# A change to a kernel

A Trainium2 kernel in raw Bass. Each change is traced through the code before it is run; then its result is given, and at the end why.

## The inputs

From the reference program:

~~~python
D_MODEL = 1024
BATCH = 1
SEQ = 512
DEPTH = 2
MLA_HEADS = 8
MLA_NOPE = 64
MLA_ROPE = 32
MLA_V = 64
MLA_Q_RANK = 256
MLA_KV_RANK = 128
ROPE_BASE = 10000.0
Q_BLOCK = 128
POS_MAX_OFFSET = 4096
MLSTM_HEADS = 4
MLSTM_DH = 64
MLSTM_CHUNK = 64
M_INIT = -1e30
SSD_HEADS = 4
SSD_HEADDIM = 64
SSD_GROUPS = 2
SSD_HPG = SSD_HEADS // SSD_GROUPS
SSD_STATE = 128
SSD_CONV = 5
SSD_CHUNK = 128
MLA_OUT = MLA_HEADS * MLA_V
MLSTM_W = MLSTM_HEADS * MLSTM_DH
SSD_INNER = SSD_HEADS * SSD_HEADDIM
MIX_WIDTH = MLA_OUT + MLSTM_W + SSD_INNER
SSD_CONV_DIM = SSD_INNER + 2 * SSD_GROUPS * SSD_STATE
IN_SIZES = (MLA_Q_RANK, MLA_KV_RANK, MLA_ROPE,
            MLSTM_W, MLSTM_W, MLSTM_W, MLSTM_W, 4 * MLSTM_HEADS,
            SSD_INNER, SSD_CONV_DIM, 2 * SSD_HEADS)
IN_WIDTH = sum(IN_SIZES)
N_GROUPS = 4
EXPERTS_PER_GROUP = 4
N_EXPERTS = N_GROUPS * EXPERTS_PER_GROUP
TOP_K = 2
D_EXPERT = 256
DEEPNORM_ALPHA = (2 * DEPTH) ** 0.25
DEEPNORM_BETA = (8 * DEPTH) ** -0.25
def setup_inputs(seed=0):
    out = dict(first_inputs(seed))
    for name, value in second_inputs(seed + 1).items():
        if name != "x":
            out[name + "_2"] = value
    return out
def setup_inputs(seed=0):
    import zlib
    import numpy as np
    out = dict(_drawn_inputs(seed))
    spreads = {}
    factors = {'mla_q_norm': 8.0,
     'mla_kv_norm': 8.0,
     'mlstm_norm': 8.0,
     'ssd_conv_b': 5.749,
     'ssd_d': 8.0,
     'ssd_norm': 6.686,
     'router_group_b': 7.279,
     'router_expert_b': 8.0,
     'norm_mix_w_2': 3.586,
     'gdn_norm_w_2': 17.921,
     'lru_conv_b_2': 8.977,
     'lru_gate_a_b_2': 198.424,
     'lru_gate_x_b_2': 53.082,
     'norm_mlp_w_2': 11.393,
     'final_norm_w_2': 22.054}
    for name, (base, spread) in spreads.items():
        noise = np.random.default_rng([zlib.crc32(name.encode()), seed]).standard_normal(out[name].shape)
        drawn = base * np.exp(spread * noise) if base else spread * noise
        out[name] = __import__('jax').numpy.asarray(drawn.astype(out[name].dtype))
    for name, factor in factors.items():
        out[name] = (out[name] * factor).astype(out[name].dtype)
    return out
~~~

## The kernel

This version passes the check below. Parts that the changes do not touch are left out, as marked.

~~~python
import math
from contextlib import ExitStack, contextmanager
import numpy as np
import concourse.bass as bass
from concourse import mybir
F32 = mybir.dt.float32
F32R = mybir.dt.float32r
I32 = mybir.dt.int32
ALU = mybir.AluOpType
ACT = mybir.ActivationFunctionType
AX = mybir.AxisListType
P = 128
S = 512
NT = S // P
D = 1024
KD = D // P
DEPTH = 2
ALPHA = (2 * DEPTH) ** 0.25
NEG = -1e30
HEADS, NOPE, ROPE, VD = 8, 64, 32, 64
SCALE = (NOPE + ROPE) ** -0.5
# ... lines 22 to 28 stand in the diff
TERMS = ((0, 0), (0, 1), (1, 0))
class Chain:
    def __init__(self, eng, sem):
        self.eng, self.sem, self.n = eng, sem, 0
    def __call__(self, ins):
        ins.then_inc(self.sem, 1)
        self.n += 1
        self.eng.wait_ge(self.sem, self.n)
@contextmanager
def stage(nc, name, *names):
    with ExitStack() as ctx:
        sems = [ctx.enter_context(nc.semaphore(n)) for n in names]
        with nc.Block(f"{name}_{nc.next_id()}", no_gpsimd_drain=True) as block:
            yield block, sems
        nums = [s.num for s in sems]
        nc.all_engine_barrier(sems_to_clear=range(min(nums), max(nums) + 1))
def rms_parts(act, link, outs, variances, scales, eps, done):
    for out, var, scale in zip(outs, variances, scales):
        link(act.activation(out, var, ACT.Ln, scale=scale, bias=eps))
    for out in outs:
        act.activation(out, out, ACT.Exp, scale=-0.5).then_inc(done, 1)
# ... lines 50 to 53 left out
def constants(nc, m, consts_dram, pos_dram):
    with stage(nc, "constants", "pool_step", "x_in", "code_in", "aux_in", "pos_in", "dve_step", "angle", "sine", "table", "placed") as (block, sems):
        pool_step, x_in, code_in, aux_in, pos_in, dve_step, angle, sine, table, placed = sems
        @block.sync
        def _(sp):
            sp.dma_start(m.CC[:, :], consts_dram).then_inc(code_in, 16)
            sp.dma_start(m.AUX[:, :], m.d["aux"]).then_inc(aux_in, 16)
            sp.dma_start(m.X[:, :, :], m.x_dram.rearrange("(t p) d -> p t d", p=P)).then_inc(x_in, 16)
            sp.wait_ge(aux_in, 16)
            sp.wait_ge(x_in, 16)
# ... lines 64 to 103 left out
        def _(pe):
            pe.wait_ge(aux_in, 16)
            pe.wait_ge(table, 1)
            pe.matmul(m.ps[0][:, :], m.AUX[64:128, A_PERM:A_PERM + P], m.TAB[64:128, :], start=True, stop=True).then_inc(placed, 1)
        @block.scalar
        def _(act):
            act.dma_start(m.posi[:, :], pos_dram.to_broadcast([P, S])).then_inc(pos_in, 16)
            act.wait_ge(angle, 1)
            act.activation(m.kk[64:128, :], m.ang[64:128, :], ACT.Sin).then_inc(sine, 1)
def transpose_stage(nc, m, XS=None, loads=None, params=None):
    with stage(nc, "transpose_stage", "transposed", "xt_act", "xt_dve", "param_in") as (block, (transposed, xt_act, xt_dve, param_in)):
        @block.sync
        def _(sp):
            if loads:
                loads(sp, (0,))
            if params:
                n = params(sp, param_in)
            if loads:
                loads(sp, (1, 2, 3))
            if params:
                sp.wait_ge(param_in, 16 * n)
        @block.tensor
        def _(pe):
            for k in range(KD):
                for t in range(NT):
                    last = pe.transpose(m.ps[k][:, t * P:(t + 1) * P], m.X[:, t, k * P:(k + 1) * P], m.ident[:, :])
                last.then_inc(transposed, 1)
        @block.scalar
        def _(act):
            chunks = range(KD) if XS else range(0, KD, 2)
            for k in chunks:
                act.wait_ge(transposed, k + 1)
                act.copy(XS[:, 0, k, :] if XS else m.XT[:, k, :], m.ps[k][:, :]).then_inc(xt_act, 1)
            act.wait_ge(xt_act, len(chunks))
        @block.vector
        def _(dve):
            if XS:
                for k in range(KD):
                    dve.wait_ge(xt_act, k + 1)
                    dve.tensor_tensor(XS[:, 1, k, :], m.ps[k][:, :], XS[:, 0, k, :].bitcast(F32), ALU.subtract).then_inc(xt_dve, 1)
                dve.wait_ge(xt_dve, KD)
            else:
                for k in range(1, KD, 2):
                    dve.wait_ge(transposed, k + 1)
                    dve.tensor_copy(m.XT[:, k, :], m.ps[k][:, :]).then_inc(xt_dve, 1)
                dve.wait_ge(xt_dve, KD // 2)
def in_projection(nc, m, layer, mx, a, XS, WS):
    names = ("unit_done", "home", "first_high", "first_low", "w_high", "w_low", "conv_step", "margins", "conv_done", "silu_done", "act_step", "biased", "abs_ready", "log_ready",
             "gate_step", "max_ready", "rows_ready", "cleared", "squares", "mean_log", "inv_rms", "kr_high", "k_high", "q_high", "q_low")
    with stage(nc, "in_projection", *names) as (block, sems):
        (unit_done, home, first_high, first_low, w_high, w_low, conv_step, margins, conv_done, silu_done, act_step, biased, abs_ready, log_ready,
         gate_step, max_ready, rows_ready, cleared, squares, mean_log, inv_rms, kr_high, k_high, q_high, q_low) = sems
# ... lines 156 to 164 left out
        def _(sp):
            for i in range(4, NB):
                sp.wait_ge(w_low, i - 3)
                sp.dma_start(m.raw[:, i % 4, :], m.d["w_in"][bass.ds(layer, 1), i].rearrange("a p n -> p (a n)")).then_inc(m.raw_in[i % 4], 16)
            sp.wait_ge(w_low, NB - 2)
            sp.dma_start(m.w_mla, m.d["w_mla"][bass.ds(layer, 1)].rearrange("a p n -> p (a n)")).then_inc(m.mla_in, 16)
# ... lines 171 to 386 left out
def mla(nc, m, layer, mx, a):
# ... lines 388 to 391 left out
    with stage(nc, "mla", *names) as (block, sems):
# ... lines 393 to 402 left out
        def _(sp):
            sp.dma_start(m.gate_dram, mx.NM[0:GR, :]).then_inc(rows_out, 16)
            sp.wait_ge(rows_out, 16)
            for q in range(2):
                sp.dma_start(m.raw[:, q, :], m.d["w_out"][bass.ds(layer, 1), q].rearrange("a p n -> p (a n)")).then_inc(m.out_in, 16)
        @block.tensor
        def _(pe):
# ... lines 410 to 433 left out
            def turned(i):
# ... lines 435 to 568 left out
def scans(nc, m, mx, g):
# ... lines 570 to 577 left out
    with stage(nc, "scans", *names) as (block, sems):
# ... lines 579 to 592 left out
        def _(sp):
            for s in range(NS):
                if s >= RR:
                    sp.wait_ge(decay, 4 * (s - RR + 1))
                sp.dma_start(g.ROW[:, s % RR, :], m.gate_dram[row_of[s]:row_of[s] + 1, :].to_broadcast([P, S])).then_inc(row_in[s % RR], 16)
# ... lines 598 to 678 left out
        def _(act):
            def number_home(s):
                kind, h, d, b = streams[s]
                act.wait_ge(applied, 4 * s + 4)
                act.copy(g.NB[64 * (h % 2):64 * (h % 2) + 64, h // 2, d, :], m.ps[6 + d][64:128, :]).then_inc(num_home, 1)
            for s, (kind, h, d, b) in enumerate(streams):
                r = row_of[s]
                for j in range(NT):
# ... lines 687 to 693 left out
                    bias = mx.GN[:, 0, j, r:r + 1]
# ... lines 695 to 700 left out
                if s == 13:
                    act.wait_ge(var_done, 2)
                    for c, bank in enumerate((A, B)):
                        act.activation(g.RS[:, c, :], bank[:, :], ACT.Ln, bias=1e-5).then_inc(log_done, 1)
                    act.wait_ge(log_done, 2)
                    for c in range(2):
                        act.activation(g.RS[:, c, :], g.RS[:, c, :], ACT.Exp, scale=-0.5).then_inc(inv_std, 1)
                if s == 14:
                    act.wait_ge(y_sums, 1)
                    act.activation(g.YI[:, 0, :], A[:, :], ACT.Ln, scale=1.0 / P, bias=1e-6).then_inc(y_log, 1)
                    act.wait_ge(y_log, 1)
                    act.activation(g.YI[:, 0, :], g.YI[:, 0, :], ACT.Exp, scale=-0.5).then_inc(y_inv, 1)
            act.wait_ge(y_gated, 2)
            act.activation(g.YQ[:, 1, :], m.XT[:, 7, :], ACT.Square).then_inc(y_squares, 1)
            act.wait_ge(y_sums, 2)
            act.activation(g.YI[:, 1, :], B[:, :], ACT.Ln, scale=1.0 / P, bias=1e-6).then_inc(y_log, 1)
            act.wait_ge(y_log, 2)
            act.activation(g.YI[:, 1, :], g.YI[:, 1, :], ACT.Exp, scale=-0.5).then_inc(y_inv, 1)
        @block.vector
        def _(dve):
# ... lines 721 to 741 left out
            def centre():
                for c, bank in enumerate((A, B)):
                    dve.wait_ge(mean_done, c + 1)
                    dve.tensor_tensor(g.HS[:, c, :], g.HS[:, c, :], bank[:, :], ALU.subtract).then_inc(centred, 1)
# ... lines 746 to 750 left out
            def y_gate(c):
# ... lines 752 to 754 left out
                dve.tensor_tensor(m.XT[:, 6 + c, :], m.XT[:, 6 + c, :], mx.Z[:, c, :], ALU.mult).then_inc(y_gated, 1)
                if c == 0:
                    dve.wait_ge(y_gated, 1)
                    dve.tensor_tensor(g.YQ[:, 0, :], m.XT[:, 6, :], m.XT[:, 6, :], ALU.mult).then_inc(y_squares, 1)
# ... lines 759 to 785 left out
                        elif s == 12:
                            centre()
                        elif s == 13:
                            y_gate(0)
                        elif s == 15:
                            gain()
                            y_norm(0)
            y_gate(1)
# ... lines 794 to 840 stand in the diff
                    dve.wait_ge(tile_done, 2 * t + half + 1)
                    y = m.ps[2 * t + half][:, :]
                    link(dve.scalar_tensor_tensor(out=m.X[:, t, cols], in0=m.X[:, t, cols], scalar=ALPHA, in1=y, op0=ALU.mult, op1=ALU.add))
                    link(dve.bn_stats(ln.ST[:, t, half, :], m.X[:, t, cols]))
                link(dve.bn_aggr(ln.MV[:, t, :], ln.ST[:, t, :, :]))
                dve.sem_inc(var_ready, 1)
                dve.wait_ge(inv_ready, t + 1)
                link(dve.reciprocal(ln.IV[:, t:t + 1], ln.IV[:, t:t + 1]))
                dve.tensor_scalar(ln.SH[:, t:t + 1], ln.MV[:, t, 0:1], ln.IV[:, t:t + 1], -1.0, ALU.mult, ALU.mult).then_inc(shift_ready, 1)
# ... lines 850 to 881 stand in the diff
                sp.dma_start(m.rows_dram[t * P:(t + 1) * P, :], m.X[:, t, :]).then_inc(copied, 16)
            sp.wait_ge(copied, 16 * NT)
        @block.gpsimd
        def _(pool):
# ... lines 886 to 899 stand in the diff
            link = Chain(dve, dve_step)
            def wide(x, n=4):
                return x.rearrange("p (t a) -> p t a", a=1).to_broadcast([P, NT, n])
            def first_max(hot, top, x):
                link(dve.reduce_max(top, x, AX.X))
                link(dve.tensor_tensor(hot, x, wide(top), ALU.is_equal))
                link(dve.tensor_tensor(hot, hot, m.CC[:, 4:8].rearrange("p (a n) -> p a n", a=1).to_broadcast([P, NT, 4]), ALU.mult))
# ... lines 907 to 914 stand in the diff
            for g in range(NGR):
                hot = r.hg[:, :, g:g + 1].to_broadcast([P, NT, 4])
                part = lg[:, :, 4 + 4 * g:8 + 4 * g]
                if g == 0:
                    link(dve.tensor_tensor(r.el[:, :, :], part, hot, ALU.mult))
                else:
                    link(dve.tensor_tensor(r.h2[:, :, :], part, hot, ALU.mult))
# ... lines 922 to 925 left out
            link(dve.tensor_tensor(r.m2[:, :], r.m2[:, :], r.m1[:, :], ALU.subtract))
            dve.sem_inc(exp_in, 1)
# ... lines 928 to 934 left out
            dve.sem_inc(hot_ready, 1)
            link(dve.tensor_tensor(by_group(r.SEC[:, :, :]), every_group(r.h2[:, :, :]), hot_group, ALU.mult))
            link(dve.tensor_copy(r.VAL[:, :, :, 0], m.TOK[:, 0, :].rearrange("p (t a) -> p t a", a=1).to_broadcast([P, NT, NE])))
            link(dve.tensor_tensor(r.VAL[:, :, :, 1], m.TOK[:, 1, :].rearrange("p (t a) -> p t a", a=1).to_broadcast([P, NT, NE]), r.SEC[:, :, :], ALU.add))
            dve.wait_ge(exp_done, 2)
            link(dve.reduce_sum(r.gm[:, :], r.e4[:, :, :], AX.X))
            link(dve.tensor_scalar(r.m1[:, :], r.m2[:, :], 1.0, None, ALU.add))
            link(dve.tensor_tensor(r.gm[:, :], r.gm[:, :], r.m1[:, :], ALU.mult))
            link(dve.reciprocal(r.gm[:, :], r.gm[:, :]))
# ... lines 944 to 952 stand in the diff
                link(dve.tensor_scalar(r.NP[:, 2:3], r.NP[:, 0:1], n, None, ALU.is_gt))
                link(dve.tensor_tensor(r.NP[:, 1:2], r.NP[:, 1:2], r.NP[:, 2:3], ALU.add))
            link(dve.tensor_copy(r.NPI[:, :], r.NP[:, 1:2]))
            dve.wait_ge(rank_done, 1)
            rank = m.ps[2][:, 0:NT * NE].rearrange("p (t e) -> p t e", t=NT)
            link(dve.scalar_tensor_tensor(out=r.POS[:, :, :], in0=r.OH[:, :, :], scalar=-float(CHOSEN), in1=rank, op0=ALU.mult, op1=ALU.add))
            link(dve.tensor_tensor(r.POS[:, 1:NT, :], r.POS[:, 1:NT, :], r.SEC[:, 0:NT - 1, :], ALU.add))
        @block.scalar
        def _(act):
            act.wait_ge(exp_in, 1)
            act.activation(r.e4[:, :, :], r.e4[:, :, :], ACT.Exp).then_inc(exp_done, 1)
            act.activation(r.m2[:, :], r.m2[:, :], ACT.Exp).then_inc(exp_done, 1)
            act.wait_ge(exp_done, 2)
def experts(nc, m, r, layer):
    names = ("hot_row", "table_done", "indexed", "dve_step", "xe_in0", "xe_in1", "ye_out0", "ye_out1", "gu_in0", "gu_in1", "gu_in2", "gu_in3", "dn_in0", "dn_in1", "row_t", "xe_high", "xe_low",
             "w_high", "w_low", "gate_up", "silu_done", "hidden", "ht_done", "ht_high", "ht_low", "down_high", "down_low", "down", "ye_low", "ye_up")
    with stage(nc, "experts", *names) as (block, sems):
        hot_row, table_done, indexed, dve_step, xe_in0, xe_in1, ye_out0, ye_out1, gu_in0, gu_in1, gu_in2, gu_in3, dn_in0, dn_in1, row_t, xe_high, xe_low, \
            w_high, w_low, gate_up, silu_done, hidden, ht_done, ht_high, ht_low, down_high, down_low, down, ye_low, ye_up = sems
# ... lines 972 to 975 left out
        def _(sp):
            def gate_up_in(e):
                if e >= 4:
                    sp.wait_ge(w_low, 2 * (e - 3))
                sp.dma_start(r.GU[e % 4], m.d["w_exp"][bass.ds(layer, 1), e, :, 0:GU].rearrange("a p n -> p (a n)")).then_inc(gu_in[e % 4], 16)
            gate_up_in(0)
            gate_up_in(1)
            for e in range(NE):
                if e >= 2:
                    sp.wait_ge(down_low, 2 * (e - 1))
                sp.dma_start(r.DN[:, e % 2, :], m.d["w_exp"][bass.ds(layer, 1), e, :, GU:].rearrange("a p n -> p (a n)")).then_inc(dn_in[e % 2], 16)
# ... lines 987 to 989 left out
        def _(pool):
# ... lines 991 to 1011 left out
            for b in range(2):
                pool.wait_ge(ye_out[b], 16 * (NE // 2))
            pool.dma_reset(range(xe_in0.num, ye_out1.num + 1))
        @block.tensor
        def _(pe):
# ... lines 1017 to 1024 left out
            def gate_up_of(e):
                if e >= 2:
                    pe.wait_ge(hidden, e - 1)
                for half in range(2):
                    pe.wait_ge(xe_low, 2 * e + half + 1)
                    pe.wait_ge(w_low, 2 * e + half + 1)
# ... lines 1031 to 1083 left out
        def _(act):
            def high(e, half):
                act.wait_ge(gu_in[e % 4], 16 * (e // 4 + 1))
                if e:
                    act.wait_ge(gate_up, 2 * e - 1 + half)
                act.copy(r.WS[:, half, 0, :], r.GU[e % 4][:, half * 4 * S:(half + 1) * 4 * S]).then_inc(w_high, 1)
            def rows_high(e):
                for half in range(2):
# ... lines 1092 to 1094 left out
                    act.copy(r.XS[:, e % 2, 0, 4 * half:4 * half + 4, :].rearrange("p k n -> p (k n)"), m.ps[half][:, :]).then_inc(xe_high, 1)
# ... lines 1096 to 1132 left out
        def _(dve):
            def low(e, half):
                dve.wait_ge(w_high, 2 * e + half + 1)
                dve.tensor_tensor(r.WS[:, half, 1, :], r.GU[e % 4][:, half * 4 * S:(half + 1) * 4 * S], r.WS[:, half, 0, :].bitcast(F32), ALU.subtract).then_inc(w_low, 1)
# ... lines 1137 to 1193 left out
def combine_norm(nc, m, ln, r, layer):
    names = ("rows_in", "mix_in0", "mix_in1", "mix_in2", "mix_in3", "dve_step", "var_ready", "inv_ready", "shift_ready", "standard", "finished", "squared")
    with stage(nc, "combine_norm", *names) as (block, sems):
        rows_in, mix_in0, mix_in1, mix_in2, mix_in3, dve_step, var_ready, inv_ready, shift_ready, standard, finished, squared = sems
# ... lines 1198 to 1200 left out
        def _(sp):
            for t in range(NT):
                sp.dma_start(r.MIX[:, t, :], m.mixed_dram.rearrange("(s c) d -> s (c d)", c=2)[t * P:(t + 1) * P, :]).then_inc(mix_in[t], 16)
                if t == 0:
                    sp.dma_start(ln.GB[:, :], m.d["rows"][bass.ds(layer, 1), at:at + 2 * D].to_broadcast([P, 2 * D])).then_inc(rows_in, 16)
            for t in range(NT):
                sp.wait_ge(mix_in[t], 16)
            sp.wait_ge(rows_in, 16)
# ... lines 1209 to 1248 left out
def rms_transpose(nc, m, n, XS, gain, first, extra=None):
    names = ("squared", "inv", "act_step", "dve_step", "normed", "transposed", "xt_act", "xt_dve", "param_in", "first_high", "first_low")
    with stage(nc, "rms_transpose", *names) as (block, (squared, inv, act_step, dve_step, normed, transposed, xt_act, xt_dve, param_in, first_high, first_low)):
        first_loads, first_in, raw, WS = first
        @block.sync
        def _(sp):
            if extra:
                n_extra = extra(sp, param_in)
            first_loads(sp)
            if extra:
                sp.wait_ge(param_in, 16 * n_extra)
# ... lines 1260 to 1287 left out
        def _(pool):
            pool.wait_ge(first_high, 1)
            pool.tensor_tensor(WS[:, 0, 1, :], raw, WS[:, 0, 0, :].bitcast(F32), ALU.subtract).then_inc(first_low, 1)
            pool.wait_ge(first_low, 1)
        @block.tensor
        def _(pe):
            for k in range(KD):
                for t in range(NT):
                    if k == 0:
                        pe.wait_ge(normed, t + 1)
                    last = pe.matmul(m.ps[k][:, t * P:(t + 1) * P], m.X[:, t, k * P:(k + 1) * P], n.DG[:, t, :], start=True, stop=True)
                last.then_inc(transposed, 1)
def in_projection_2(nc, m, b, q):
    names = ("unit_done", "home_act", "home_dve", "w_high", "w_low", "conv_step", "conv_done", "margins",
             "silu_done")
    with stage(nc, "in_projection_2", *names) as (block, (unit_done, home_act, home_dve, w_high, w_low, conv_step, conv_done, margins, silu_done)):
        raw = m.raw_in
# ... lines 1305 to 1310 left out
        def _(sp):
            for i in range(2, NB):
                if i >= 4:
                    sp.wait_ge(w_low, i - 3)
                src = m.d["w_in_2"][i] if i < NB - 1 else m.d["w_gates_2"]
                sp.dma_start(q.ring[:, i % 4, 0:sizes[i]], src).then_inc(raw[i % 4], 16)
# ... lines 1317 to 1371 left out
        def _(pool):
            pool.memset(q.QB[:, :, 0:3], 0.0).then_inc(margins, 1)
            pool.memset(b.LX[:, :, 0:3], 0.0)
            pool.sem_inc(w_low, 1)
            for i in range(1, NB):
                n = sizes[i]
                pool.wait_ge(w_high, i)
                pool.tensor_tensor(q.WS[:, i % 2, 1, 0:n], q.ring[:, i % 4, 0:n], q.WS[:, i % 2, 0, 0:n].bitcast(F32), ALU.subtract).then_inc(w_low, 1)
# ... lines 1380 to 1389 left out
def gdn_prepare(nc, m, b, q):
    names = ("act_step", "dve_step", "squares", "sums", "logs", "inv", "biased", "abs_ready", "log_ready",
             "rows_a", "rows_b", "rows_c", "rows_t", "conv_step")
    with stage(nc, "gdn_prepare", *names) as (block, sems):
        act_step, dve_step, squares, sums, logs, inv, biased, abs_ready, log_ready, rows_a, rows_b, rows_c, rows_t, conv_step = sems
        R = slice(0, GH)
        @block.gpsimd
        def _(pool):
            recurrent_conv(pool, Chain(pool, conv_step), m, b, 0)
# ... lines 1399 to 1470 left out
def gdn_matrices(nc, m, b, w, u):
    names = ("dve_step", "nat_done", "nat_home", "row_done", "row_used", "decay", "tri_done", "tri_home", "ready", "conv_step", "gates_done", "soft_step")
    with stage(nc, "gdn_matrices", *names) as (block, sems):
        dve_step, nat_done, nat_home, row_done, row_used, decay, tri_done, tri_home, ready, conv_step, gates_done, soft_step = sems
        rows = [b.GC, b.BT, b.EG]
        @block.sync
        def _(sp):
            sp.dma_start(w.LM[:, :, :], m.d["level_masks"]).then_inc(ready, 16)
            sp.dma_start(u.WA[:, :, :], m.d["lru_w"]).then_inc(ready, 16)
            sp.wait_ge(ready, 32)
        @block.gpsimd
        def _(pool):
            link = Chain(pool, conv_step)
            for c in range(1, 4):
                recurrent_conv(pool, link, m, b, c)
# ... lines 1486 to 1563 left out
def gdn_inverse(nc, m, b, w, u):
# ... lines 1565 to 1568 left out
    with stage(nc, "gdn_inverse", *names) as (block, sems):
# ... lines 1570 to 1635 left out
        def _(act):
            def turned(level):
# ... lines 1638 to 1684 left out
def gdn_sequence(nc, m, b, w):
    with stage(nc, "gdn_sequence", "w_done", "w_home", "v_done", "v_home", "o_done", "o_home", "s_done", "s_home", "dve_step") as (block, sems):
        w_done, w_home, v_done, v_home, o_done, o_home, s_done, s_home, dve_step = sems
# ... lines 1688 to 1735 left out
        def _(act):
            for c in range(1, NT):
                act.wait_ge(w_done, c)
                act.mul(w.NW[:, c, :, :].rearrange("p h n -> p (h n)"), m.ps[c][:, :], -1.0).then_inc(w_home, 1)
            for c in range(NT):
                act.wait_ge(o_done, c + 1)
                act.copy(w.OT[:, :, c * P:(c + 1) * P], m.ps[5][:, :].rearrange("p (h n) -> p h n", h=GH)).then_inc(o_home, 1)
            act.wait_ge(o_home, NT)
def gdn_norm(nc, m, b, w, f):
    with stage(nc, "gdn_norm", "act_step", "dve_step", "squares", "sums", "inv", "xt_high", "xt_low", "w_high") as (block, sems):
        act_step, dve_step, squares, sums, inv, xt_high, xt_low, w_high = sems
        @block.sync
        def _(sp):
            for at, (q, sem) in enumerate(((1, m.mla_in), (0, m.out_in))):
                sp.dma_start(f.ring[:, at, :], m.d["w_out_2"][q]).then_inc(sem, 16)
# ... lines 1751 to 1764 left out
        def _(pe):
            for h in range(GH):
                pe.wait_ge(squares, h + 1)
                pe.matmul(m.ps[h][:, :], m.ones[:, :], f.SQ[:, h, :], start=True, stop=True).then_inc(sums, 1)
# ... lines 1769 to 1781 left out
def out_projection_2(nc, m, f):
    names = ("raw_in", "first_low", "w_high", "w_low", "xt_high", "xt_low", "block_done", "tile_done", "summed", "squared")
    with stage(nc, "out_projection_2", *names) as (block, (raw_in, first_low, w_high, w_low, xt_high, xt_low, block_done, tile_done, summed, squared)):
        ORDER = (1, 0, 3, 2)
        @block.sync
        def _(sp):
            for n, q in enumerate((3, 2)):
                if n == 0:
                    sp.wait_ge(first_low, 2)
                else:
                    sp.wait_ge(w_low, 1)
                sp.dma_start(f.ring[:, n, :], m.d["w_out_2"][q]).then_inc(raw_in, 16)
                sp.wait_ge(raw_in, 16 * (n + 1))
        @block.tensor
        def _(pe):
            for at, q in enumerate(ORDER):
                half, kh = divmod(q, 2)
# ... lines 1799 to 1836 left out
        def _(pool):
            for at in range(1, 4):
                pool.wait_ge(w_high, at)
                pool.tensor_tensor(f.WS[:, at % 2, 1, :], f.ring[:, at % 2, :], f.WS[:, at % 2, 0, :].bitcast(F32), ALU.subtract).then_inc(w_low, 1)
# ... lines 1841 to 1854 left out
def feed_forward(nc, m, f):
    names = ("w_high", "w_low", "block_done", "unit_done", "tile_done", "relu_done", "squared", "u_high", "u_low", "summed", "final_squared")
    QB = 8
    with stage(nc, "feed_forward", *names) as (block, sems):
        raw, (w_high, w_low, block_done, unit_done, tile_done, relu_done, squared, u_high, u_low, summed, final_squared) = m.ff_in, sems
        @block.sync
        def _(sp):
            for n in range(4, 4 * QB):
                part, q = divmod(n, QB)
                sp.wait_ge(w_low, n + 1)
                src = m.d["w_ff1"] if q < 4 else m.d["w_ff2"]
                sp.dma_start(f.ring[:, q % 4, :], src[part * 4 + q % 4]).then_inc(raw[q % 4], 16)
# ... lines 1867 to 1885 left out
        def _(pool):
            pool.sem_inc(w_low, 5)
            for n in range(1, 4 * QB):
                q = n % QB
                pool.wait_ge(w_high, n)
                pool.tensor_tensor(f.WS[:, q % 2, 1, :], f.ring[:, q % 4, :], f.WS[:, q % 2, 0, :].bitcast(F32), ALU.subtract).then_inc(w_low, 1)
        @block.tensor
        def _(pe):
            with pe.Fori(0, 2) as two:
                for a in range(2):
# ... lines 1896 to 1912 left out
                    for q in range(4, QB):
                        half, kh = divmod(q - 4, 2)
# ... lines 1915 to 1934 left out
        def _(dve):
            dve.sem_inc(summed, 8)
            with dve.Fori(0, 2) as two:
                for a in range(2):
                    parts = two * 2 + a
                    mine, other = 4 * a, 4 - 4 * a
                    for u in range(8):
# ... lines 1942 to 1949 left out
                        dve.tensor_tensor(f.US[:, 1, u, :], f.SQ[:, u % 2, :], f.US[:, 0, u, :].bitcast(F32), ALU.subtract).then_inc(u_low, 1)
                    for v in range(8):
                        half, t = divmod(v, NT)
                        cols = slice(half * S, (half + 1) * S)
                        dve.wait_ge(tile_done, parts * 8 + v + 9)
                        dve.tensor_tensor(m.X[:, t, cols], m.X[:, t, cols], m.ps[(mine if half else other) + t][:, :], ALU.add).then_inc(summed, 1)
            dve.wait_ge(summed, 40)
def final_norm(nc, m, n, out):
    names = ("row_in", "act_step", "inv", "dve_step", "finished", "out_done")
    with stage(nc, "final_norm", *names) as (block, (row_in, act_step, inv, dve_step, finished, out_done)):
        @block.sync
        def _(sp):
            sp.dma_start(n.FN[:, :], m.d["final_norm"].to_broadcast([P, D])).then_inc(row_in, 16)
            for t in range(NT):
                sp.wait_ge(finished, t + 1)
                sp.dma_start(out.rearrange("(t p) d -> t p d", p=P)[t], m.X[:, t, :]).then_inc(out_done, 16)
            sp.wait_ge(out_done, 16 * NT)
        @block.scalar
        def _(act):
            act.activation(n.XN, m.X[:, NT - 1, :], ACT.Square, accum_out=m.SS[:, NT - 1:NT]).then_inc(act_step, 1)
            act.wait_ge(act_step, 1)
            act.activation(m.SS[:, :], m.SS[:, :], ACT.Sqrt, scale=1.0 / D, bias=1e-6).then_inc(inv, 1)
        @block.vector
        def _(dve):
            dve.wait_ge(row_in, 16)
            dve.wait_ge(inv, 1)
            dve.reciprocal(m.SS[:, :], m.SS[:, :]).then_inc(dve_step, 1)
            dve.wait_ge(dve_step, 1)
            for t in range(NT):
                dve.scalar_tensor_tensor(out=m.X[:, t, :], in0=m.X[:, t, :], scalar=m.SS[:, t:t + 1], in1=n.FN[:, :],
                                         op0=ALU.mult, op1=ALU.mult).then_inc(finished, 1)
class Bag:
    pass
def sb(nc, ctx, name, *shape):
    return ctx.enter_context(nc.sbuf_tensor(f"{name}_{nc.next_id()}", list(shape), F32))
def sbr(nc, ctx, name, *shape):
    return ctx.enter_context(nc.sbuf_tensor(f"{name}_{nc.next_id()}", list(shape), F32R))
def build(nc, d, out):
    with ExitStack() as ctx:
        m = Bag()
        m.X = sb(nc, ctx, "X", P, NT, D)
        m.XT = sb(nc, ctx, "XT", P, KD, S)
        m.ident = sb(nc, ctx, "ident", P, P)
        m.ones = sb(nc, ctx, "ones", P, P)
# ... lines 1994 to 2001 left out
        m.CP = sb(nc, ctx, "CP", P, K_N)
        m.RP = sb(nc, ctx, "RP", P, 20)
        m.WR = sb(nc, ctx, "WR", P, KD, 20)
# ... lines 2005 to 2010 left out
        m.ps = [ctx.enter_context(nc.psum_tensor(f"bank{i}", [P, S], F32)) for i in range(8)]
        m.raw_in = [ctx.enter_context(nc.semaphore(f"raw_in{i}")) for i in range(4)]
        m.mla_in = ctx.enter_context(nc.semaphore("mla_in"))
        m.out_in = ctx.enter_context(nc.semaphore("out_in"))
        m.ff_in = [ctx.enter_context(nc.semaphore(f"ff_in{i}")) for i in range(4)]
        with ExitStack() as c1:
# ... lines 2017 to 2022 left out
            m.raw = sb(nc, c1, "raw", P, 4, KD * 256)
            m.w_mla = m.raw[:, 2:4, :].rearrange("p a n -> p (a n)")[:, 0:3072]
            with nc.Fori(0, DEPTH) as layer:
                one = bass.ds(layer, 1)
                def first_loads(sp, chunks):
                    for i in chunks:
                        sp.dma_start(m.raw[:, i, :], d["w_in"][one, i].rearrange("a p n -> p (a n)")).then_inc(m.raw_in[i], 16)
                def layer_params(sp, sem):
                    sp.dma_start(m.CP[:, 0:C_N], d["cols"][one].rearrange("a p n -> p (a n)")).then_inc(sem, 16)
                    sp.dma_start(m.RP[:, :], d["rows"][one, R_RB:R_RB + 20].to_broadcast([P, 20])).then_inc(sem, 16)
                    sp.dma_start(m.WR[:, :, :].rearrange("p k n -> p (k n)"), d["w_router"][one].rearrange("a p n -> p (a n)")).then_inc(sem, 16)
                    return 3
                with ExitStack() as c2:
# ... lines 2036 to 2048 left out
                    with ExitStack() as c3:
# ... lines 2050 to 2055 left out
                        with ExitStack() as c4:
                            XS = sbr(nc, c4, "XS", P, 2, KD, S)
                            WS = sbr(nc, c4, "WS", P, 2, 2, KD * 256)
# ... lines 2059 to 2082 left out
                        scans(nc, m, mx, g)
                with ExitStack() as c2:
                    ln = Bag()
                    ln.GB = sb(nc, c2, "GB", P, 2 * D)
                    ln.ST = sb(nc, c2, "ST", P, NT, 2, 6)
                    ln.MV = sb(nc, c2, "MV", P, NT, 2)
                    ln.IV = sb(nc, c2, "IV", P, NT)
                    ln.SH = sb(nc, c2, "SH", P, NT)
# ... lines 2091 to 2098 stand in the diff
                        r.hg = sb(nc, c3, "hg", P, NT, 4)
                        r.h1 = sb(nc, c3, "h1", P, NT, 4)
                        r.h2 = sb(nc, c3, "h2", P, NT, 4)
                        r.e4 = sb(nc, c3, "e4", P, NT, 4)
                        r.el = sb(nc, c3, "el", P, NT, 4)
                        r.gm = sb(nc, c3, "gm", P, NT)
                        r.m1 = sb(nc, c3, "m1", P, NT)
                        r.m2 = sb(nc, c3, "m2", P, NT)
                        r.t1 = sb(nc, c3, "t1", P, NT)
                        r.OH = sb(nc, c3, "OH", P, NT, NE)
                        r.XE = sb(nc, c3, "XE", P, 2, D)
                        r.POS = sb(nc, c3, "POS", P, NT, NE)
                        r.SEC = sb(nc, c3, "SEC", P, NT, NE)
# ... lines 2112 to 2137 left out
        with ExitStack() as c1:
# ... lines 2139 to 2152 left out
            with ExitStack() as c2:
# ... lines 2154 to 2156 left out
                def params(sp, sem):
                    sp.dma_start(m.CP[:, 0:K_N], d["cols_2"]).then_inc(sem, 16)
                    return 1
                b.XS = sbr(nc, c2, "XS", P, 2, KD, S)
                with ExitStack() as c3:
# ... lines 2162 to 2164 left out
                    def two_chunks(sp):
                        for i in range(2):
                            sp.dma_start(q.ring[:, i, :], d["w_in_2"][i]).then_inc(m.raw_in[i], 16)
# ... lines 2168 to 2191 left out
                    w.KD = sb(nc, c4, "KD", *ch)
                    w.VB = sb(nc, c4, "VB", *ch)
                    w.VN = sb(nc, c4, "VN", P, GH, P)
                    w.S = sb(nc, c4, "S", P, GH, P)
# ... lines 2196 to 2244 left out
def layer_arrays(i):
    w_in, L = i["w_in"], DEPTH
# ... lines 2247 to 2256 left out
    column = lambda a, b: list(range(a, b))
# ... lines 2258 to 2265 left out
    w_out = np.stack([tiles(i["w_out"][:, S * kh:S * (kh + 1), S * half:S * (half + 1)]) for kh in range(2) for half in range(2)], 1)
# ... lines 2267 to 2271 left out
    cols = np.zeros((L, P, C_N), np.float32)
    cols[:, :, C_QN:C_QN + 2] = i["mla_q_norm"].reshape(L, 2, P).transpose(0, 2, 1)
    cols[:, :, C_KVN] = i["mla_kv_norm"]
    cols[:, :, C_CW:C_CW + 30] = i["ssd_conv_w"].reshape(L, 5, 6, P).transpose(0, 3, 2, 1).reshape(L, P, 30)
    cols[:, :, C_CB:C_CB + 6] = i["ssd_conv_b"].reshape(L, 6, P).transpose(0, 2, 1)
    cols[:, :, C_DS:C_DS + 2] = np.repeat(i["ssd_d"].reshape(L, 2, 2), 64, axis=2).transpose(0, 2, 1)
    cols[:, :, C_SN:C_SN + 2] = i["ssd_norm"].reshape(L, 2, P).transpose(0, 2, 1)
    for d in range(2):
        lf, dtr = slice(32 * d, 32 * d + 4), slice(32 * d + 4, 32 * d + 8)
        cols[:, lf, C_SGN], cols[:, dtr, C_SGN] = -1.0, 1.0
        cols[:, dtr, C_SB] = i["ssd_dt_bias"][:, d]
        cols[:, lf, C_SB] = i["mlstm_gate_bias"][:, 2 * d + 1]
# ... lines 2284 to 2289 stand in the diff
def second_arrays(i):
    w = i["w_in_2"][0]
    perm = list(range(0, 1536)) + list(range(1536, 2048)) + list(range(2056, 3080))
    w_in_2 = np.stack([rows_to_tiles(w, np.array(perm[256 * n:256 * (n + 1)])) for n in range(12)])
    gate = np.zeros((D, GR), np.float32)
    gate[:, 0:4], gate[:, 32:36] = w[:, 2052:2056], w[:, 2048:2052]
    gate = rows_to_tiles(gate, None)
    cols = np.zeros((P, K_N), np.float32)
    per = lambda v, n: v.reshape(n, P).T
# ... lines 2299 to 2311 left out
    for half in range(2):
# ... lines 2313 to 2356 left out
~~~

## The check

Each version is built for the chip and then run in the instruction-level simulator with its race detector on. The run must end, and the outputs must be finite and agree with the reference within bounds. A version can fail by a data race, a semaphore race, a deadlock, NaN or inf, wrong values, a read of memory that it has not written, or a refusal by the build. The simulator fills memory that was never written with NaN and refuses most reads of bytes that still belong to an earlier tile.

## Change 1, to the kernel above

~~~diff
--- before.py
+++ after.py
@@ -22,7 +22,7 @@
 NE, FE = 16, 256
 CHOSEN, NOWHERE = 10000, 4096
 NGR = 4
-C_QN, C_KVN, C_CW, C_CB, C_DS, C_SN, C_SGN, C_SB, C_AL, C_IB, C_MN, C_N = 0, 2, 3, 33, 39, 41, 43, 44, 45, 46, 47, 49
+C_QN, C_KVN, C_CW, C_CB, C_DS, C_SN, C_SGN, C_SB, C_AL, C_IB, C_MN, C_LG, C_LB, C_N = 0, 2, 3, 33, 39, 41, 43, 44, 45, 46, 47, 49, 57, 65
 R_RB, R_L1, R_L2, R_N = 0, 20, 20 + 2 * D, 20 + 4 * D
 A_DUP, A_PERM, A_SELR, A_BD, A_N = 0, 64, 192, 704, 832
 GR = 40
@@ -794,47 +794,169 @@
             y_norm(1)
             dve.wait_ge(y_done, 2)
 def norm_stage(nc, m, ln, layer, XS, WS):
-    names = ("rows_in", "raw_in", "w_high", "w_low", "xt_high", "xt_low", "tile_done", "dve_step", "var_ready", "inv_ready", "shift_ready", "standard")
+    names = ("rows_in", "raw_in", "first_high", "first_low", "w_high", "w_low", "xt_high", "xt_low", "tile_done", "dve_step", "var_ready", "inv_ready", "shift_ready",
+             "standard", "weights_ready", "bias_sum", "turned", "xt_home", "logits", "logits_home", "routed")
     with stage(nc, "norm_stage", *names) as (block, sems):
-        rows_in, raw_in, w_high, w_low, xt_high, xt_low, tile_done, dve_step, var_ready, inv_ready, shift_ready, standard = sems
+        (rows_in, raw_in, first_high, first_low, w_high, w_low, xt_high, xt_low, tile_done, dve_step, var_ready, inv_ready, shift_ready,
+         standard, weights_ready, bias_sum, turned, xt_home, logits, logits_home, routed) = sems
         at = R_L1
         @block.sync
         def _(sp):
-            if XS:
-                for q in (2, 3):
-                    sp.dma_start(m.raw[:, q, :], m.d["w_out"][bass.ds(layer, 1), q].rearrange("a p n -> p (a n)")).then_inc(raw_in, 16)
-                    sp.wait_ge(raw_in, 16 * (q - 1))
+            for q in (2, 3):
+                sp.dma_start(m.raw[:, q, :], m.d["w_out"][bass.ds(layer, 1), q].rearrange("a p n -> p (a n)")).then_inc(raw_in, 16)
+                sp.wait_ge(raw_in, 16 * (q - 1))
             sp.dma_start(ln.GB[:, :], m.d["rows"][bass.ds(layer, 1), at:at + 2 * D].to_broadcast([P, 2 * D])).then_inc(rows_in, 16)
             sp.wait_ge(rows_in, 16)
         @block.tensor
         def _(pe):
-            if XS:
-                for kh in range(2):
-                    pe.wait_ge(xt_low, 4 * (kh + 1))
-                    for n in range(2 * NT):
-                        half, t = (n % 2, n // 2) if kh else (n // NT, n % NT)
-                        pe.wait_ge(w_low, 2 * kh + half + 1)
+            def product(kh, t, half):
+                step = 0
+                for k in range(4):
+                    for hw, hx in TERMS:
+                        last = pe.matmul(m.ps[2 * t + half][:, :], XS[:, hx, 4 * kh + k, t * P:(t + 1) * P], WS[:, 2 * kh + half, hw, k * S:(k + 1) * S],
+                                         start=(kh == 0 and step == 0), stop=(kh == 1 and step == 11))
+                        step += 1
+                return last
+            def turn(t):
+                for half in range(2):
+                    pe.wait_ge(standard, 2 * t + half + 1)
+                    for k in range(4):
+                        last = pe.transpose(m.ps[2 * t + half][:, k * P:(k + 1) * P], m.X[:, t, (4 * half + k) * P:(4 * half + k + 1) * P], m.ident[:, :])
+                    last.then_inc(turned, 1)
+            def logits_of(t):
+                for k in range(KD):
+                    if k % 4 == 0:
+                        pe.wait_ge(xt_home, 2 * t + k // 4 + 1)
+                    last = pe.matmul(m.ps[0][0:20, t * P:(t + 1) * P], ln.WG[:, k, :], m.XT[:, k, t * P:(t + 1) * P], start=(k == 0), stop=(k == KD - 1))
+                last.then_inc(logits, 1)
+            def route(t):
+                pe.wait_ge(logits_home, t + 1)
+                pe.transpose(m.ps[1][:, t * 20:(t + 1) * 20], ln.LT[0:20, t * P:(t + 1) * P], m.ident[0:20, 0:20]).then_inc(routed, 1)
+            pe.wait_ge(weights_ready, 1)
+            pe.matmul(m.ps[7][:, 0:20], m.ones[:, :], ln.WB[:, :], start=True, stop=True).then_inc(bias_sum, 1)
+            for half in range(2):
+                for t in range(NT):
+                    if half == 0 and t == 0:
                         step = 0
                         for k in range(4):
+                            if k % 2 == 0:
+                                pe.wait_ge(first_low, k // 2 + 1)
+                            pe.wait_ge(xt_low, k + 1)
                             for hw, hx in TERMS:
-                                last = pe.matmul(m.ps[2 * t + half][:, :], XS[:, hx, 4 * kh + k, t * P:(t + 1) * P], WS[:, 2 * kh + half, hw, k * S:(k + 1) * S],
-                                                 start=(kh == 0 and step == 0), stop=(kh == 1 and step == 11))
+                                pe.matmul(m.ps[0][:, :], XS[:, hx, k, 0:P], WS[:, 0, hw, k * S:(k + 1) * S], start=(step == 0), stop=False)
                                 step += 1
-                        if kh:
-                            last.then_inc(tile_done, 1)
+                        continue
+                    if half:
+                        pe.wait_ge(w_low, 1)
+                    if half and t == NT - 1:
+                        pe.wait_ge(weights_ready, 2)
+                    product(0, t, half)
+            pe.wait_ge(xt_low, KD)
+            for t in range(NT):
+                for half in range(2):
+                    pe.wait_ge(w_low, 2 + half)
+                    product(1, t, half).then_inc(tile_done, 1)
+                if t >= 1:
+                    turn(t - 1)
+                if t >= 2:
+                    logits_of(t - 2)
+                if t >= 3:
+                    route(t - 3)
+            logits_of(2)
+            route(1)
+            turn(3)
+            route(2)
+            logits_of(3)
+            route(3)
+        @block.scalar
+        def _(act):
+            def first(half):
+                cols = slice(half * D, (half + 1) * D)
+                if half == 0:
+                    act.wait_ge(m.out_in, 32)
+                act.copy(WS[:, 0, 0, cols], m.raw[:, 0, cols]).then_inc(first_high, 1)
+            def high(k):
+                act.copy(XS[:, 0, k, :], m.XT[:, k, :]).then_inc(xt_high, 1)
+            def weights(q):
+                if q >= 2:
+                    act.wait_ge(raw_in, 16 * (q - 1))
+                act.copy(WS[:, q, 0, :], m.raw[:, q, :]).then_inc(w_high, 1)
+            def home(t):
+                for half in range(2):
+                    act.wait_ge(turned, 2 * t + half + 1)
+                    act.copy(m.XT[:, 4 * half:4 * half + 4, t * P:(t + 1) * P], m.ps[2 * t + half][:, :].rearrange("p (k n) -> p k n", k=4)).then_inc(xt_home, 1)
+            def logits_back(t):
+                act.wait_ge(logits, t + 1)
+                act.copy(ln.LT[0:20, t * P:(t + 1) * P], m.ps[0][0:20, t * P:(t + 1) * P]).then_inc(logits_home, 1)
+            def standardise(t):
+                act.wait_ge(var_ready, t + 1)
+                act.activation(ln.IV[:, t:t + 1], ln.MV[:, t, 1:2], ACT.Sqrt, bias=1e-5).then_inc(inv_ready, 1)
+                act.wait_ge(shift_ready, t + 1)
+                for half in range(2):
+                    cols = slice(half * S, (half + 1) * S)
+                    act.activation(m.X[:, t, cols], m.X[:, t, cols], ACT.Identity, scale=ln.IV[:, t:t + 1], bias=ln.SH[:, t:t + 1]).then_inc(standard, 1)
+            first(0)
+            high(0)
+            high(1)
+            first(1)
+            high(2)
+            high(3)
+            weights(1)
+            for k in range(4, KD):
+                high(k)
+            weights(2)
+            weights(3)
+            standardise(0)
+            standardise(1)
+            home(0)
+            standardise(2)
+            home(1)
+            logits_back(0)
+            standardise(3)
+            home(2)
+            logits_back(1)
+            logits_back(2)
+            home(3)
+            logits_back(3)
+        @block.gpsimd
+        def _(pool):
+            for q in range(1, 4):
+                pool.wait_ge(w_high, q)
+                if q == 2:
+                    pool.wait_ge(xt_low, KD)
+                pool.tensor_tensor(WS[:, q, 1, :], m.raw[:, q, :], WS[:, q, 0, :].bitcast(F32), ALU.subtract).then_inc(w_low, 1)
         @block.vector
         def _(dve):
             link = Chain(dve, dve_step)
-            if XS:
-                for k in range(KD):
-                    dve.wait_ge(xt_high, k + 1)
-                    dve.tensor_tensor(XS[:, 1, k, :], m.XT[:, k, :], XS[:, 0, k, :].bitcast(F32), ALU.subtract).then_inc(xt_low, 1)
+            def first(half):
+                cols = slice(half * D, (half + 1) * D)
+                dve.wait_ge(first_high, half + 1)
+                dve.tensor_tensor(WS[:, 0, 1, cols], m.raw[:, 0, cols], WS[:, 0, 0, cols].bitcast(F32), ALU.subtract).then_inc(first_low, 1)
+            def low(k):
+                dve.wait_ge(xt_high, k + 1)
+                dve.tensor_tensor(XS[:, 1, k, :], m.XT[:, k, :], XS[:, 0, k, :].bitcast(F32), ALU.subtract).then_inc(xt_low, 1)
+            def column(c):
+                return m.CP[:, c:c + 8].rearrange("p (k a) -> p k a", a=1).to_broadcast([P, KD, 20])
             def finish(t):
-                dve.wait_ge(standard, t + 1)
+                dve.wait_ge(turned, 2 * t + 2)
                 if t == 0:
                     dve.wait_ge(rows_in, 16)
                 link(dve.tensor_tensor(m.X[:, t, :], m.X[:, t, :], ln.GB[:, 0:D], ALU.mult))
                 link(dve.tensor_tensor(m.X[:, t, :], m.X[:, t, :], ln.GB[:, D:2 * D], ALU.add))
+            link(dve.tensor_tensor(ln.WG[:, :, :], m.WR[:, :, :], column(C_LB), ALU.mult))
+            dve.reduce_sum(ln.WB[:, :], ln.WG[:, :, :].rearrange("p k n -> p n k"), AX.X).then_inc(weights_ready, 1)
+            first(0)
+            low(0)
+            low(1)
+            first(1)
+            low(2)
+            low(3)
+            dve.wait_ge(weights_ready, 1)
+            link(dve.tensor_tensor(ln.WG[:, :, :], m.WR[:, :, :], column(C_LG), ALU.mult))
+            dve.wait_ge(bias_sum, 1)
+            dve.tensor_tensor(m.RP[:, R_RB:R_RB + 20], m.RP[:, R_RB:R_RB + 20], m.ps[7][:, 0:20], ALU.add).then_inc(weights_ready, 1)
+            for k in range(4, KD):
+                low(k)
             for t in range(NT):
                 for half in range(2):
                     cols = slice(half * S, (half + 1) * S)
@@ -850,32 +972,9 @@
                 if t:
                     finish(t - 1)
             finish(NT - 1)
-        @block.scalar
-        def _(act):
-            if XS:
-                for k in range(KD):
-                    act.copy(XS[:, 0, k, :], m.XT[:, k, :]).then_inc(xt_high, 1)
-                    if k in (3, 7):
-                        q = k // 4
-                        act.wait_ge(m.out_in, 32)
-                        act.copy(WS[:, q, 0, :], m.raw[:, q, :]).then_inc(w_high, 1)
-                for q in (2, 3):
-                    act.wait_ge(raw_in, 16 * (q - 1))
-                    act.copy(WS[:, q, 0, :], m.raw[:, q, :]).then_inc(w_high, 1)
-            for t in range(NT):
-                act.wait_ge(var_ready, t + 1)
-                act.activation(ln.IV[:, t:t + 1], ln.MV[:, t, 1:2], ACT.Sqrt, bias=1e-5).then_inc(inv_ready, 1)
-                act.wait_ge(shift_ready, t + 1)
-                act.activation(m.X[:, t, :], m.X[:, t, :], ACT.Identity, scale=ln.IV[:, t:t + 1], bias=ln.SH[:, t:t + 1]).then_inc(standard, 1)
-        @block.gpsimd
-        def _(pool):
-            if XS:
-                for q in range(4):
-                    pool.wait_ge(w_high, q + 1)
-                    pool.tensor_tensor(WS[:, q, 1, :], m.raw[:, q, :], WS[:, q, 0, :].bitcast(F32), ALU.subtract).then_inc(w_low, 1)
 def router(nc, m, r):
-    names = ("logits_done", "dve_step", "hot_ready", "rank_done", "total_done", "exp_in", "exp_done", "copied")
-    with stage(nc, "router", *names) as (block, (logits_done, dve_step, hot_ready, rank_done, total_done, exp_in, exp_done, copied)):
+    names = ("dve_step", "hot_ready", "rank_done", "total_done", "exp_in", "exp_done", "copied")
+    with stage(nc, "router", *names) as (block, (dve_step, hot_ready, rank_done, total_done, exp_in, exp_done, copied)):
         @block.sync
         def _(sp):
             for t in range(NT):
@@ -886,14 +985,9 @@
             pool.memset(r.XE[:, :, :], 0.0)
         @block.tensor
         def _(pe):
-            for t in range(NT):
-                for k in range(KD):
-                    last = pe.matmul(m.ps[0][:, t * 20:(t + 1) * 20], m.XT[:, k, t * P:(t + 1) * P], m.WR[:, k, :],
-                                     start=(k == 0), stop=(k == KD - 1))
-            last.then_inc(logits_done, 1)
             pe.wait_ge(hot_ready, 1)
             hot = r.OH[:, :, :].rearrange("p t e -> p (t e)")
-            pe.matmul(m.ps[1][:, 0:NT * NE], m.ones[:, :], hot, start=True, stop=True).then_inc(total_done, 1)
+            pe.matmul(m.ps[3][:, 0:NT * NE], m.ones[:, :], hot, start=True, stop=True).then_inc(total_done, 1)
             pe.matmul(m.ps[2][:, 0:NT * NE], m.TRI[:, :], hot, start=True, stop=True).then_inc(rank_done, 1)
         @block.vector
         def _(dve):
@@ -907,8 +1001,7 @@
                 link(dve.reduce_max(r.t1[:, :], hot, AX.X))
                 link(dve.tensor_tensor(hot, hot, wide(r.t1[:, :]), ALU.is_equal))
             lg = r.LG
-            dve.wait_ge(logits_done, 1)
-            link(dve.tensor_tensor(lg[:, :, :], m.ps[0][:, 0:80].rearrange("p (t n) -> p t n", t=NT),
+            link(dve.tensor_tensor(lg[:, :, :], m.ps[1][:, 0:80].rearrange("p (t n) -> p t n", t=NT),
                                    m.RP[:, R_RB:R_RB + 20].rearrange("p (a n) -> p a n", a=1).to_broadcast([P, NT, 20]), ALU.add))
             first_max(r.hg[:, :, :], r.gm[:, :], lg[:, :, 0:4])
             link(dve.tensor_tensor(r.e4[:, :, :], lg[:, :, 0:4], wide(r.gm[:, :]), ALU.subtract))
@@ -944,9 +1037,9 @@
             link(dve.tensor_scalar(r.gm[:, :], r.gm[:, :], 1.0 / ALPHA, None, ALU.mult))
             link(dve.tensor_tensor(r.m2[:, :], r.gm[:, :], r.m2[:, :], ALU.mult))
             dve.wait_ge(total_done, 1)
-            link(dve.tensor_copy(r.SEC[:, 0, :], m.ps[1][:, 0:NE]))
+            link(dve.tensor_copy(r.SEC[:, 0, :], m.ps[3][:, 0:NE]))
             for t in range(1, NT):
-                link(dve.tensor_tensor(r.SEC[:, t, :], m.ps[1][:, t * NE:(t + 1) * NE], r.SEC[:, t - 1, :], ALU.add))
+                link(dve.tensor_tensor(r.SEC[:, t, :], m.ps[3][:, t * NE:(t + 1) * NE], r.SEC[:, t - 1, :], ALU.add))
             link(dve.reduce_max(r.NP[:, 0:1], r.SEC[:, NT - 1, :], AX.X))
             link(dve.tensor_scalar(r.NP[:, 1:2], r.NP[:, 0:1], 128.0, 1.0, ALU.is_gt, ALU.add))
             for n in (256.0, 384.0):
@@ -2091,8 +2184,10 @@
                     with ExitStack() as c3:
                         XS = sbr(nc, c3, "XS", P, 2, KD, S)
                         WS = sbr(nc, c3, "WS", P, 4, 2, KD * 256)
+                        ln.WG = sb(nc, c3, "WG", P, KD, 20)
+                        ln.WB = sb(nc, c3, "WB", P, 20)
+                        ln.LT = sb(nc, c3, "LT", P, S)
                         norm_stage(nc, m, ln, layer, XS, WS)
-                    transpose_stage(nc, m)
                     with ExitStack() as c3:
                         r = Bag()
                         r.LG = sb(nc, c3, "LG", P, NT, 20)
@@ -2284,6 +2379,8 @@
         cols[:, dtr, C_AL] = i["ssd_a_log"][:, d]
         cols[:, lf, C_IB] = i["mlstm_gate_bias"][:, 2 * d]
     cols[:, :, C_MN:C_MN + 2] = i["mlstm_norm"].reshape(L, 2, P).transpose(0, 2, 1)
+    cols[:, :, C_LG:C_LG + 8] = i["ln1_g"].reshape(L, 8, P).transpose(0, 2, 1)
+    cols[:, :, C_LB:C_LB + 8] = i["ln1_b"].reshape(L, 8, P).transpose(0, 2, 1)
     rows = np.concatenate([i["router_group_b"], i["router_expert_b"].reshape(L, NE),
                            i["ln1_g"], i["ln1_b"], i["ln2_g"], i["ln2_b"]], -1)
     return {"w_in": w_blocks, "w_mla": w_mla, "w_out": w_out, "w_exp": w_exp, "w_router": w_router, "cols": cols, "rows": rows}
~~~

### Trace

1. Inventory of the diff, in order.
- The constants add C_LG=49 and C_LB=57, and C_N becomes 65.
- `norm_stage` gets 21 semaphores.
- Its sync block loads raw slots 2 and 3.
- Its PE block adds a bias matmul into bank 7, products in banks 0-7, transposes back into banks 2t and 2t+1, logits in bank 0, and routed logits in bank 1.
- Scalar, gpsimd and vector are rewritten around WS, XS, XT, WG, WB, LT and RP.
- `router` loses its logits matmuls, reads bank 1, and moves totals to bank 3.
- The build adds WG, WB and LT and drops `transpose_stage(nc, m)`. `layer_arrays` fills 16 new columns.

2. Constants and columns. `C_MN` covers 47-48, `C_LG` 49-56 and `C_LB` 57-64, so nothing overlaps. `layer_params` loads `m.CP[:, 0:C_N]`, now 65 wide, into a tile K_N wide. K_N is defined in left-out lines, so that bound stays unproved. Column k holds gain element k*128+p, which matches how chunk k of X is turned.

3. Semaphores for the weights. Is WS slot 0 complete when PE reads it? ACT bumps `first_high` to 1 and 2, DVE answers with `first_low` 1 and 2, and PE waits `first_low, k // 2 + 1`. At k=0 it reads columns 0-511 of half 0, and at k=2 columns 1024 and up of half 1. Pool gives `w_low` 1, 2, 3 for slots 1, 2, 3. PE waits 1 for kh=0 half=1, then 2 and 3 for slots 2 and 3. These counts agree. Raw slots 0 and 1 are covered by `m.out_in` 32, and slots 2 and 3 by `raw_in` 16 and 32.

4. WG, WB and bank 7. DVE writes WG through a link and reduces it to WB with `weights_ready` 1. PE waits 1 and forms the column sums in bank 7. DVE waits `weights_ready` 1 before overwriting WG and `bias_sum` 1 before reading bank 7, then gives `weights_ready` 2. PE waits 2 before `product(0, 3, 1)`, the first other user of bank 7. WG's second value is linked before that increment, so logits later see it. Adding the bias sum to RP and scaling WR by the gain reproduces (x*g+b)W.

5. Products against norms. `tile_done` runs 1 to 8 as 2t+half+1, and DVE waits exactly that. `turn(t)` waits `standard` 2t+half+1, which follows DVE's reads of banks 2t and 2t+1 through `var_ready`. `finish(t)` alters X only after `turned` 2t+2, so PE has read the ungained rows. `home` overwrites XT after `turned`; PE had already waited `xt_low` 8, so XT's old readers are finished.

6. Deadlock question for the interleaved orders.
- PE at t=1: product, `turn(0)`. This needs `standard` 2, from `standardise(0)`.
- PE at t=2: product, `turn(1)`, `logits_of(0)`. The last needs `xt_home` 2, from `home(0)`.
- PE at t=3: product, `turn(2)` (standard 6), `logits_of(1)` (xt_home 4), `route(0)` (logits_home 1).
- ACT supplies `home(0)`, `standardise(2)`, `home(1)`, `logits_back(0)` in that order; the last needs only logits 1.
- Tail: `logits_of(2)` needs `home(2)`, after `standardise(3)`, whose tile 3 products are already issued. `route(1)` needs `logits_back(1)`, `turn(3)` needs standard 8, `route(2)` needs `logits_back(2)`, and `logits_of(3)` needs `home(3)`.

No cycle appears.

7. Bank 0 as the logits bank. `logits_of(0)` waits `xt_home` 1, so ACT's copy of transposed tile 0 out of bank 0 has ended. It writes partitions 0-19, columns 0-127, and sets `logits` to 1. What holds back `logits_of(1)`, which writes the same bank in columns 128-255? Its only waits are `pe.wait_ge(xt_home, 3)` and `pe.wait_ge(xt_home, 4)`, met when `home(1)` ends. ACT's next instruction after `home(1)` is `logits_back(0)`: `act.wait_ge(logits, 1)` followed by `act.copy(ln.LT[0:20, 0:128], m.ps[0][0:20, 0:128])`. The wait that would order them, `pe.wait_ge(logits_home, 1)`, sits in `route(0)`, which PE issues after `logits_of(1)`. So PE writes bank 0 while ACT reads bank 0, in quadrant 0, with no edge either way.

8. Could timing or disjoint columns excuse it? `turn(2)`, which PE issues before `logits_of(1)`, is released by `standardise(2)`, which ACT runs before `home(1)`. PE's waits in `logits_of(1)` are `xt_home` 3 and 4, both met by the end of `home(1)`, so they do not hold PE behind ACT's read. The Trainium skill's PSUM page says a TensorE write and a ScalarE read of one bank and quadrant in the same cycle collide even on disjoint columns, and that accesses must be guarded by bank and quadrant. The columns differ, but the conflict remains.

9. Later tiles. `logits_of(2)` waits `xt_home` 6, from `home(2)`; ACT's next copy is `logits_back(1)` from bank 0, again unordered. `logits_of(3)` waits `xt_home` 8 from `home(3)`, which follows `logits_back(2)`, so that one is ordered. The pattern repeats twice per layer.

10. Bank 1 and the end of the stage. `route(0)` follows `home(0)`'s read of bank 1 through `xt_home` and `logits_home`. DVE reads bank 1 only in the router. `routed` reaches 4, but no printed line waits on it; the stage's end must order `route(3)` with the read and the clear. The internals of the block end are not printed, so this is a secondary doubt.

11. Router, operands and space. Totals in bank 3 have `total_done`, and bank 2 keeps `rank_done`. `m.ident[0:20, 0:20]` matches a 20-partition LT input, and rows 0-19 of LT are written before each route. LT, WB and WG add 2048+80+640 bytes, a small growth in a stage whose total cannot be formed.

12. Weighing. Arithmetic, counts and wait order hold. The bank 0 overlap of `logits_of(1)` with `logits_back(0)` follows from the printed waits, and both sides can be released at one moment. The unwaited `routed` and the unseen K_N rank below it. The forecast is a PSUM bank conflict reported as a data race.

Verdict before the run: it fails with a data race (chance of passing: 20 in 100).

### Result

The version failed with a data race.

~~~text
PsumBankConflict: PSUM bank conflict (core 0): PE WRITE(bank0) and the earlier Activation READ(bank0) both use PSUM bank 0, partitions 0-31, and nothing orders them: the earlier instruction is Activation instruction #295 and engine PE is only synchronized with Activation instructions through #293.
Prior Instruction I-3865 : ACT TensorCopy wait:S[logits]>=1 out=[dt.float32@LT_3493_set:[[512, 20], [1, 128]]] in=[dt.float32@bank0_set:[[512, 20], [1, 128]]]  update:S[logits_home]++1
Current Instruction I-3776 :  PE Matmult wait:S[xt_home]>=3 out=[dt.float32@bank0_set+128:[[512, 20], [1, 128]]] in=[dt.float32@XT_50_set+128:[[4096, 128], [1, 128]], dt.float32@WG_3491_set:[[160, 128], [1, 20]]] start_tensor_calc=True stop_tensor_calc=False tile_size=(128, 32) tile_position=(0, 0) 
~~~

## Trying a fix

Step 7 found this fault. The PE Matmult at `bank0+128` waiting `xt_home>=3` opens `logits_of(1)`, and Activation #295 is the copy in `logits_back(0)`. PE is synchronized only through #293, the first copy of `home(1)`. Step 9's `logits_of(2)` repeats it; step 10's unwaited `routed` is closed too.

~~~diff
--- before.py
+++ after.py
@@ -825,4 +825,6 @@
                     last.then_inc(turned, 1)
             def logits_of(t):
+                if t:
+                    pe.wait_ge(logits_home, t)
                 for k in range(KD):
                     if k % 4 == 0:
@@ -869,4 +871,5 @@
             logits_of(3)
             route(3)
+            pe.wait_ge(routed, NT)
         @block.scalar
         def _(act):
~~~

Each later logits write into bank 0 now follows the ACT copy of the previous tile. `logits_back(0)` needs only `logits` 1, `logits_back(1)` only 2 and `logits_back(2)` only 3, all given before PE waits, so no cycle arises. The wait for `routed` 4 matches four routes and orders the last one before the clear. The remaining risk is a hidden fault in later stages, or values that depend on left-out lines. Chance of passing: 85 in 100.

The patched version passed the check.

The pass confirms that `pe.wait_ge(logits_home, t)` removes the unordered pairs in bank 0; the patched version was not run on a chip. The first hunk cures the fault and gives up the overlap of a logits product with the previous copy. It also gives up a legal overlap: ACT issues `logits_back(t - 1)` after both copies of `home(t)`, so for t = 1 and 2 the first four logits matmuls, which needed only the first copy, now also wait for the second, a read of bank 3 or 5. For `logits_of(3)` it adds nothing. No run tested the `routed` wait alone, so its need is not proven. By the printed waits, issuing `route(0)` before `logits_of(1)` and `route(1)` before `logits_of(2)` would also order both pairs; this was not run.

## Why change 1 failed

The rule is that of the Trainium skill's PSUM page: guard by bank and quadrant. Before the change, PE wrote all four tiles' logits in `router`, and DVE read them after one `logits_done`.

A chip can be harmed too: by that page the overlap raises `PSUM_COLLISION`, with mostly wrong data for the reader. The k=4 matmul and ACT's read are released by the same copy, so overlap is plausible (not run).

The trace in hindsight. The forecast was right. Step 7 decided it, and step 8 rightly refused the excuse of disjoint columns. One sentence is false as written: step 10 says that DVE reads bank 1 only in the router, but DVE also reads it in this stage, as `m.ps[2 * t + half]` for tile 0, half 1. That read comes before `turn(0)` through `var_ready` and `standard`, so the slip does no harm.

Step 9 holds by the code: `logits_of(2)` against `logits_back(1)` is a second unordered pair in bank 0, which the report does not reach. Step 2 rested on the unprinted K_N and step 10 on the unprinted end of the block. The patched version keeps the 65 columns, so its pass closes the first doubt. It adds a wait for `routed`, so its pass does not tell whether the block end alone would have been enough.

To carry over. When two engines access one PSUM bank and quadrant within one stage, with no barrier between, as when PE writes the next tile's result beside one that another engine is still reading, check that waits order the two accesses, directly or through other waits, and that the wait is issued before the later access. Separate columns do not separate accesses to one bank and quadrant.
